# A change to a kernel

A Trainium2 kernel in raw Bass. Each change is traced through the code before it is run; then its result is given, and at the end why.

## The inputs

From the reference program:

~~~python
D_MODEL = 1024
BATCH = 1
SEQ = 512
DEPTH = 2
CHUNK = 64
EPS = 1e-6
NEG_INF = -1e30
ATTN_HEADS = 8
ATTN_KV_HEADS = 2
ATTN_GROUP = ATTN_HEADS // ATTN_KV_HEADS
ATTN_HEAD_DIM = 64
ATTN_WIDTH = ATTN_HEADS * ATTN_HEAD_DIM
ATTN_KV_WIDTH = ATTN_KV_HEADS * ATTN_HEAD_DIM
WINDOW = 128
WINDOW_CHUNKS = WINDOW // CHUNK
BAND = WINDOW_CHUNKS * CHUNK
NUM_BUCKETS = 32
MAX_DISTANCE = 128
POOL_WIDTH = D_MODEL // 2
POOL_WINDOWS = (2, 4, 8, 16)
POOL_GROUPS = len(POOL_WINDOWS)
POOL_GROUP_DIM = POOL_WIDTH // POOL_GROUPS
SSM_WIDTH = D_MODEL
SSM_HEAD_DIM = 64
SSM_HEADS = SSM_WIDTH // SSM_HEAD_DIM
SSM_GROUPS = 4
SSM_HEADS_PER_GROUP = SSM_HEADS // SSM_GROUPS
SSM_STATE = 128
SSM_CONV = 4
SSM_CHUNK = CHUNK
SSM_CONV_DIM = SSM_WIDTH + 2 * SSM_GROUPS * SSM_STATE
N_BRANCHES = 3
IN_WIDTH = sum(IN_SPLITS)
kernel_name = "hybrid_gated_streaming_block"
_drawn_inputs = setup_inputs
def setup_inputs(seed: int = 0) -> dict:
    key = jax.random.key(seed)
    ks = jax.random.split(key, 24)
    f32 = jnp.float32
    def nrm(k, shape, sc):
        return jax.random.normal(k, shape, f32) * sc
    dt0 = jnp.exp(jax.random.uniform(ks[12], (DEPTH, SSM_HEADS), f32, float(np.log(1e-3)), float(np.log(1e-1))))
    return {
        'x': nrm(ks[0], (BATCH, SEQ, D_MODEL), 1.0),
        'c': nrm(ks[1], (BATCH, D_MODEL), 1.0),
        'w_ada': nrm(ks[2], (DEPTH, D_MODEL, 3 * D_MODEL), 0.5 * D_MODEL ** -0.5),
        'b_ada': nrm(ks[3], (DEPTH, 3 * D_MODEL), 0.02),
        'norm_w': 1.0 + nrm(ks[4], (DEPTH, D_MODEL), 0.02),
        'w_in': nrm(ks[5], (DEPTH, D_MODEL, IN_WIDTH), D_MODEL ** -0.5),
        'rel_bias': nrm(ks[6], (NUM_BUCKETS, ATTN_HEADS), 0.5),
        'attn_sinks': nrm(ks[7], (DEPTH, ATTN_HEADS), 1.0),
        'pool_w': nrm(ks[8], (DEPTH, POOL_GROUPS, POOL_GROUP_DIM, POOL_GROUP_DIM), POOL_GROUP_DIM ** -0.5),
        'pool_scale': 1.0 + nrm(ks[9], (DEPTH, POOL_WIDTH), 0.1),
        'conv_w': nrm(ks[10], (DEPTH, SSM_CONV, SSM_CONV_DIM), SSM_CONV ** -0.5),
        'conv_b': nrm(ks[11], (DEPTH, SSM_CONV_DIM), 0.02),
        'dt_bias': dt0 + jnp.log(-jnp.expm1(-dt0)),
        'a_log': jnp.log(jax.random.uniform(ks[13], (DEPTH, SSM_HEADS), f32, 1.0, 16.0)),
        'd_skip': 1.0 + nrm(ks[14], (DEPTH, SSM_HEADS), 0.1),
        'ssm_norm_w': 1.0 + nrm(ks[15], (DEPTH, SSM_WIDTH), 0.02),
        'w_pa': nrm(ks[16], (DEPTH, ATTN_WIDTH, D_MODEL), ATTN_WIDTH ** -0.5),
        'w_pb': nrm(ks[17], (DEPTH, POOL_WIDTH, D_MODEL), POOL_WIDTH ** -0.5),
        'w_pc': nrm(ks[18], (DEPTH, SSM_WIDTH, D_MODEL), SSM_WIDTH ** -0.5),
        'w_out': nrm(ks[19], (DEPTH, D_MODEL, D_MODEL), D_MODEL ** -0.5),
        'final_norm_w': 1.0 + nrm(ks[20], (D_MODEL,), 0.02),
    }
def setup_inputs(seed=0):
    import zlib
    import numpy as np
    out = dict(_drawn_inputs(seed))
    spreads = {}
    factors = {'norm_w': 6.944,
     'rel_bias': 4.758,
     'attn_sinks': 8.0,
     'pool_scale': 4.02,
     'conv_b': 64.0,
     'd_skip': 200.0,
     'ssm_norm_w': 192.149,
     'final_norm_w': 27.304,
     'a_log': 2.864}
    for name, (base, spread) in spreads.items():
        noise = np.random.default_rng([zlib.crc32(name.encode()), seed]).standard_normal(out[name].shape)
        drawn = base * np.exp(spread * noise) if base else spread * noise
        out[name] = __import__('jax').numpy.asarray(drawn.astype(out[name].dtype))
    for name, factor in factors.items():
        out[name] = (out[name] * factor).astype(out[name].dtype)
    return out
~~~

## The kernel

This version passes the check below. Parts that the changes do not touch are left out, as marked.

~~~python
from contextlib import ExitStack
import numpy as np
import concourse.bass as bass
from concourse import mybir
F32 = mybir.dt.float32
F32R = mybir.dt.float32r
ALU = mybir.AluOpType
ACT = mybir.ActivationFunctionType
AX_X = mybir.AxisListType.X
ds = bass.ds
P = 128
SEQ, D, DEPTH = 512, 1024, 2
CHUNK = 64
PAIR = 2 * CHUNK
PAIRS = SEQ // PAIR
KT = D // P
# ... lines 17 to 23 left out
BT_ = PW // P
# ... lines 25 to 33 left out
U_QKV, U_GA, U_Z, U_XBC, U_MIX, U_B, U_C, U_OUT, COUPLES = 0, 3, 5, 9, 17, 29, 37, 45, 49
# ... lines 35 to 37 left out
QUADS = DEPTH * KT // 4
# ... lines 39 to 43 left out
    n = np.abs(rel)
    exact = half // 2
    large = exact + (np.log(np.maximum(n, 1) / exact) / np.log(MAX_DIST / exact) * (half - exact)).astype(np.int32)
    return (rel > 0) * half + np.where(n < exact, n, np.minimum(large, half - 1))
def bucket_onehot():
    hot = np.zeros((BUCKETS, BANDW), np.float32)
# ... lines 50 to 75 stand in the diff
    w_ada_t = w_ada.rearrange("l (k p) n -> l k p n", p=P)
    w_pa_t = w_pa.rearrange("l (k p) n -> l p k n", p=P)
    w_pb_t = w_pb.rearrange("l (k p) n -> l p k n", p=P)
    w_pc_t = w_pc.rearrange("l (k p) n -> l p k n", p=P)
    w_out_t = w_out.rearrange("l (k p) n -> l p k n", p=P)
    pool_w_t = pool_w.rearrange("l g p n -> l p g n")
    x_t = x.rearrange("b (t p) n -> (b p) t n", p=P)
    out_t = out.rearrange("b (t p) n -> (b p) t n", p=P)
    with ExitStack() as ctx:
        def sb(name, shape, dt=F32):
            return ctx.enter_context(nc.sbuf_tensor(name, shape, dt))
        def sem(name):
            return ctx.enter_context(nc.semaphore(name))
# ... lines 89 to 109 left out
        cols = sb("cols", [P, DEPTH, V_ROWS])
        lcol = sb("lcol", [P, V_ROWS + 24 + KT])
        fcol = sb("fcol", [P, 2 * KT])
        mod = sb("mod", [P, DEPTH, 2 * KT])
# ... lines 114 to 116 left out
        sink = sb("sink", [P, DEPTH, HEADS])
        hpar = sb("hpar", [SH, 4, DEPTH])
        dskip = sb("dskip", [P, DEPTH, KT])
# ... lines 120 to 180 left out
        s_yo, s_st, s_stz, s_stu = sem("y_off"), sem("states"), sem("state_zeroed"), sem("state_updated")
        s_yd, s_yu, s_yz, s_ysq = sem("y_diag"), sem("y_combined"), sem("y_gated"), sem("y_squared")
        s_yn, s_y = sem("y_norm_product"), sem("y_normed")
        s_pm = sem("pool_product")
        s_yb32, s_ybh, s_yb = sem("yb_f32"), sem("yb_hi_done"), sem("yb_ready")
        s_ych, s_yc = sem("yc_hi_done"), sem("yc_ready")
# ... lines 187 to 193 stand in the diff
                return buf[:, i]
            return buf[:, ds(i, 1)].rearrange("p a n -> p (a n)")
        def col_at(i):
            return slice(i, i + 1) if isinstance(i, int) else ds(i, 1)
        def tok_at(p):
            return slice(p * PAIR, (p + 1) * PAIR) if isinstance(p, int) else ds(p * PAIR, PAIR)
# ... lines 200 to 203 left out
        stage_v = big[:, 4096:4096 + DEPTH * P].rearrange("p (l n) -> p l n", l=DEPTH)
# ... lines 205 to 210 left out
        ada_acc = tmp[:, 0:DEPTH * 2 * D].rearrange("p (l n) -> p l n", l=DEPTH)
# ... lines 212 to 215 left out
        def _(sp):
            sp.dma_start(stage_e[0:KT, :], c.rearrange("b (a p) -> (b a) p", p=P)).then_inc(s_crow, 16)
            def slabs(q):
                for b in range(4):
                    if q > 0:
                        sp.wait_ge(s_adau[b], q)
                    l, k = divmod(q * 4 + b, KT)
                    sp.dma_start(slab[b], w_ada_t[l, k, :, 0:2 * D]).then_inc(s_ada[b], 16)
            slabs(0)
            for l in range(DEPTH):
                for first, src in ((V_BADA, b_ada), (V_NORM, norm_w), (V_PSC, pool_scale), (V_CB, conv_b),
                                   (V_SNW, ssm_norm_w)):
                    rows = src[l].rearrange("(a p) -> a p", p=P)
                    sp.dma_start(stage_v[first:first + rows.shape[0], l, :], rows).then_inc(s_rows, 16)
                sp.dma_start(stage_v[V_CW:V_CW + CONV * CT, l, :],
                             conv_w[l].rearrange("k (a p) -> (k a) p", p=P)).then_inc(s_rows, 16)
            sp.dma_start(stage_e[KT:2 * KT, :], final_norm_w.rearrange("(a p) -> a p", p=P)).then_inc(s_rows, 16)
            with nc.allow_non_contiguous_dma("three tables of 32 values"):
                for i, src in enumerate((dt_bias, a_log, d_skip)):
                    sp.dma_start(hpar[:, i, :], src.rearrange("l h -> h l")).then_inc(s_small, 16)
            sp.dma_start(sm[:, 0:DEPTH, :], attn_sinks.unsqueeze(0).broadcast_to([P, DEPTH, HEADS])
                         ).then_inc(s_small, 16)
            sp.dma_start(stage_rel, rel_bias).then_inc(s_small, 16)
            sp.dma_start(stage_hot, onehot).then_inc(s_small, 16)
            sp.dma_start(icnt[:, :, :], inv_count.unsqueeze(0).broadcast_to([P, BT_, 16])).then_inc(s_small, 16)
            for q in range(1, QUADS):
                slabs(q)
            sp.wait_ge(s_bndc, 1)
            sp.dma_start(band.rearrange("h (q r) -> h q r", r=BANDW),
                         stage_band.unsqueeze(1).broadcast_to([HEADS, CHUNK, BANDW])).then_inc(s_bndw, 16)
            sp.wait_ge(s_bndw, 16)
            def load(l, u, b, w, col, kt=KT):
                sp.wait_ge(s_split[b], (l * COUPLES + u) * 2)
# ... lines 249 to 262 stand in the diff
                             .rearrange("a p k n -> (a p) k n")).then_inc(s_dtw, 16)
                section(l, U_QKV, 6, w_in_t, COL_Q)
                sp.wait_ge(s_stu, l * 2 * PAIRS)
                for par, half, e in np.ndindex(2, 2, 2):
                    keys = ((1 - half) if par == 0 else half) * CHUNK
                    skew = bass.AP(tensor=band.tensor, offset=band.offset + e * CHUNK * BANDW + CHUNK - 1 + keys,
                                   ap=[[BANDW - 1, CHUNK], [2 * CHUNK * BANDW, BT_], [1, CHUNK]])
                    dst = heads_of(buf_s[par * CHUNK:(par + 1) * CHUNK, :], HEADS, P)
                    sp.dma_start(dst[:, e * BT_:(e + 1) * BT_, half * CHUNK:(half + 1) * CHUNK], skew
                                 ).then_inc(s_bias, 16)
                sp.wait_ge(s_pm, l * PAIRS)
# ... lines 274 to 299 stand in the diff
                filled[0] += 1
                pool.wait_ge(s_c0, filled[0])
            nc.gpsimd.memset(eps[:, :], EPS)
            alone(nc.gpsimd.memset(ident[:, :], 0.0))
            nc.gpsimd.affine_select(out=ident[:, :], in_=ident[:, :], compare_op=ALU.not_equal, fill=1.0,
                                    base=0, pattern=[[-1, P]], channel_multiplier=1).then_inc(s_ident, 1)
# ... lines 306 to 309 left out
            alone(nc.gpsimd.memset(later[:, :], 0.0))
            for par in range(2):
                rows = slice(par * CHUNK, (par + 1) * CHUNK)
                alone(nc.gpsimd.affine_select(out=tri[rows, :], in_=tri[rows, :], compare_op=ALU.is_gt, fill=1.0,
                                              base=0, pattern=[[-1, CHUNK]], channel_multiplier=1))
                alone(nc.gpsimd.affine_select(out=later[rows, rows], in_=later[rows, rows], compare_op=ALU.is_ge,
# ... lines 316 to 327 stand in the diff
                    nc.gpsimd.tensor_tensor(w_lo[:, b, k:k + BT_, :], raw[:, b, k:k + BT_, :],
# ... lines 329 to 348 stand in the diff
                    for m in range(2):
                        split(l, u + 1 + m, 0)
                        split(l, u + 1 + m, 1, BT_)
                section(l, U_B, KT, BT_)
# ... lines 353 to 359 stand in the diff
                pe.wait_ge(s_evac[b], l * COUPLES + u)
                for k in range(kt):
                    if k % BT_ == 0:
                        pe.wait_ge(s_split[b], (l * COUPLES + u) * 2 + (k + BT_) * 2 // kt)
                    if ready is not None:
                        pe.wait_ge(ready, l * KT + k + 1)
# ... lines 366 to 386 left out
            for l in range(DEPTH):
# ... lines 388 to 409 left out
            spread(psC0, rms, 1)
            for l in range(DEPTH):
                pe.wait_ge(s_adau[3], (l + 1) * QUADS // DEPTH)
                for j in range(2 * KT):
                    last = mm(psA[:, l * 2 * KT + j:l * 2 * KT + j + 1], ada_acc[:, l, j * P:(j + 1) * P],
                              ones[:, 0:1])
# ... lines 416 to 422 stand in the diff
                    rows = slice(e * HD, (e + 1) * HD)
                    k_t = qkv[rows, 4, :] if e == kv else k_swap[rows, :]
                    own = 2 * p * CHUNK
                    prev = max(own - CHUNK, 0)
                    q0 = qkv[rows, i, own:own + CHUNK]
                    q1 = qkv[rows, i, own + CHUNK:own + PAIR]
# ... lines 429 to 489 left out
                    pe.wait_ge(s_btk, l * PAIRS + p + 1)
                rows = slice(par * 64, par * 64 + 64)
                for g in range(SG):
                    last = mm(psC[:, g * 256:(g + 1) * 256], buf_b[rows, g * P:(g + 1) * P],
                              buf_r[rows, g * 256:(g + 1) * 256])
                last.then_inc(s_st, 1)
# ... lines 496 to 502 stand in the diff
                        rows = slice(par * 64, par * 64 + 64)
                        c0 = par * 512 + i * 64
                        last = mm(psA[e * 64:(e + 1) * 64, c0:c0 + 64],
                                  buf_x[rows, h * 64:(h + 1) * 64], buf_w[rows, h * 64:(h + 1) * 64])
                last.then_inc(s_yd, 1)
            def pool_mm(l, p):
                pe.wait_ge(s_evac[0], l * COUPLES + U_MIX + p * MIX + 1)
                pe.wait_ge(s_stu, (l * PAIRS + p + 1) * 2)
                mm(psC0, poolw[:, p, :], pooled).then_inc(s_pm, 1)
            def norm_mm(l, p):
                pe.wait_ge(s_ysq, l * PAIRS + p + 1)
                for g in range(SG):
                    for t in range(2):
# ... lines 516 to 522 stand in the diff
                for k in range(KT):
                    for b in range(2):
                        if b == 0:
                            pe.wait_ge(s_h, l * KT + k + 1)
                        mm(main[b][:, :], w_hi[:, b, k, :], h_hi[:, k, :], k == 0, False)
                        mm(main[b][:, :], w_hi[:, b, k, :], h_lo[:, k, :], False, False)
                        last = mm(main[b][:, :], w_lo[:, b, k, :], h_hi[:, k, :], False, k == KT - 1)
                        if k == KT - 1:
                            last.then_inc(s_tile[b], 1)
                pe.wait_ge(s_dts, l + 1)
                for k in range(KT):
                    cut = slice(k * SH, k * SH + P)
                    mm(psC0, dt_hi[:, cut], h_hi[:, k, :], k == 0, False)
# ... lines 536 to 542 stand in the diff
                    pe.wait_ge(s_evac[b], l * COUPLES + U_XBC)
                for t in range(PAIRS):
                    last = nc.tensor.transpose(psC1[:, t * P:(t + 1) * P], qkv[:, 5, t * P:(t + 1) * P], ident[:, :])
                last.then_inc(s_vT, 1)
                pe.wait_ge(s_gsu[1], (l + 1) * (KT // 2))
                for j in range(KT):
# ... lines 549 to 555 stand in the diff
                    nc.tensor.transpose(psC0[:, (PAIRS + t) * SH:(PAIRS + t + 1) * SH],
                                        buf_w[0:SH, 512 + t * P:512 + (t + 1) * P], ident[0:SH, 0:SH])
# ... lines 558 to 564 stand in the diff
                    h_tile(l, u, 0)
                    h_tile(l, u, 1)
                    h_tile(l, u + 1, 0)
                    probs_t(l, p)
                    h_tile(l, u + 1, 1)
                    if p == 0:
# ... lines 571 to 573 left out
                for p in range(PAIRS):
# ... lines 575 to 593 left out
                    if p == 0:
                        pe.wait_ge(s_ya, (l + 1) * PAIRS)
                        pe.wait_ge(s_pw, (l + 1) * 16)
                    tile(l, u + 1, 1, y_hi, y_lo, 0, BT_)
                    pool_mm(l, p)
                    h_tile(l, u + 2, 0)
# ... lines 600 to 616 stand in the diff
                spread(psC0, rms, l + 2)
            for t in range(PAIRS):
                pe.wait_ge(s_fn, t + 1)
                ps = psA if t % 2 == 0 else psB
                if t >= 2:
                    pe.wait_ge(s_fc, t - 1)
# ... lines 623 to 626 left out
        def _(act):
            def f(o, i, func, **kw):
                return nc.scalar.activation(o, i, func, **kw)
            def w_hi_part(l, u, b, kt=KT):
                act.wait_ge(s_tile[b], l * COUPLES + u)
                act.wait_ge(s_raw[b], (l * COUPLES + u) * 16 + 16)
                for k in range(0, kt, BT_):
                    f(w_hi[:, b, k:k + BT_, :], raw[:, b, k:k + BT_, :], ACT.Copy).then_inc(s_hi[b], 2 * BT_ // kt)
            def squares(j, base, l=None, updated=None):
                for b in range(2):
                    if l is not None:
                        w_hi_part(l, j + (U_OUT + 1), b)
                    if updated is not None:
                        act.wait_ge(s_evac[b], updated)
                    act.wait_ge(s_sum, base + j * 2)
# ... lines 642 to 646 left out
            act.wait_ge(s_cT, 1)
            f(fcol[:, 0:KT], main[0][:, 0:KT], ACT.Silu).then_inc(s_cact, 1)
            act.wait_ge(s_small, 16 * N_SMALL)
            f(hpar[:, 3, :], hpar[:, 1, :], ACT.Exp).then_inc(s_ea0, 1)
            for t in range(PAIRS):
                ps = psA if t % 2 == 0 else psB
# ... lines 653 to 666 stand in the diff
                          ).then_inc(s_hhi, 1)
                def evac(u, b, dst, func, kt=KT):
                    w_hi_part(l, u + 1, b, kt)
                    act.wait_ge(s_tile[b], l * COUPLES + u + 1)
                    f(dst, main[b][:, :], func).then_inc(s_evac[b], 1)
# ... lines 672 to 681 left out
                for b in range(2):
                    evac(2, b, qkv[:, 4 + b], ACT.Copy)
                act.wait_ge(s_evac[0], l * COUPLES + 3)
                for e in range(2):
                    act.dma_start(k_swap[e * 64:(e + 1) * 64, :],
# ... lines 687 to 706 stand in the diff
                            w_hi_part(l, p * 2 + (U_XBC + i // 2 + 1), b)
                        act.wait_ge(s_xbc, l * CT + p * 4 + max(i - 1, 0))
                        act.wait_ge(s_tile[b], l * COUPLES + p * 2 + (U_XBC + i // 2 + 1))
                        f(cvb[:, b, :], main[b][:, :], ACT.Identity, bias=lcol[:, ds(p * 4 + (V_CB + i), 1)],
                          scale=lcol[:, ds(p * 4 + (V_CW + (CONV - 1) * CT + i), 1)]).then_inc(s_cv, 1)
                    def conv_silu(i):
                        b = i % 2
                        act.wait_ge(s_evac[b], l * COUPLES + p * 2 + (U_XBC + i // 2 + 1))
                        f(at(xbc, p * 4 + i), cvb[:, b, :], ACT.Silu).then_inc(s_xbc, 1)
                    w_hi_part(l, p * 2 + U_XBC, 1)
# ... lines 717 to 723 left out
                    conv_silu(0)
                    first_tap(2)
                    conv_silu(1)
                    act.wait_ge(s_pT, l * PAIRS + p + 1)
                    f(buf_w, psB[:, :], ACT.Copy).then_inc(s_pTc, 1)
# ... lines 729 to 735 stand in the diff
                        act.wait_ge(s_tile[0], l * COUPLES + u + (2 + m))
                        act.wait_ge(s_evac[1], l * COUPLES + u + (1 + m))
                        f(gate, main[0][:, :], ACT.Sigmoid).then_inc(s_evac[0], 1)
                    w_hi_part(l, u, 1)
                    act.wait_ge(s_diff, l * PAIRS + p + 1)
# ... lines 741 to 761 left out
                    f(g_inv, g_log, ACT.Exp, scale=-0.5).then_inc(s_gseed, 1)
                def gate_tile(u):
                    act.wait_ge(s_tile[0], l * COUPLES + u + 1)
                    act.wait_ge(s_evac[1], l * COUPLES + u)
                    f(gate, main[0][:, :], ACT.Sigmoid).then_inc(s_evac[0], 1)
# ... lines 767 to 788 stand in the diff
                gate_tile(U_OUT - 1)
                w_hi_part(l, U_OUT, 0)
# ... lines 791 to 801 stand in the diff
            for t in range(PAIRS):
                ps = psA if t % 2 == 0 else psB
                act.wait_ge(s_fT, t + 1)
                f(stage_x[:, t, :], ps[:, :], ACT.Copy).then_inc(s_fc, 1)
                act.wait_ge(s_fc, t + 1)
                act.dma_start(out_t[:, t, :], stage_x[:, t, :]).then_inc(s_out, 16)
# ... lines 808 to 814 stand in the diff
                tt(sum_sq, sum_sq, misc[:, b, :], ALU.add).then_inc(s_sum, 1)
                dve.wait_ge(s_sum, base + j * 2 + (b + 1))
            def inverse_root(sems, summed, n, ps):
                dve.wait_ge(summed, n)
                ts_(q_mean, ps[:, 0:4], EPS, None, ALU.add).then_inc(sems[0], 1)
                dve.wait_ge(sems[1], n)
                ch.link(nc.vector.reciprocal(q_inv, q_root))
                ch.link(stt(q_tmp, q_inv, -0.5, q_inv, ALU.mult, ALU.mult))
                ch.link(tt(q_tmp, q_tmp, q_mean, ALU.mult))
                stt(q_inv, q_tmp, 1.5, q_inv, ALU.add, ALU.mult).then_inc(sems[2], 1)
            ch.link(nc.vector.memset(ada_acc, 0.0))
# ... lines 826 to 835 left out
            nc.vector.tensor_copy(cols[:, :, :], psC0[:, 0:2 * P].rearrange("p (l n) -> p l n", l=DEPTH)[:, :, 0:V_ROWS]
# ... lines 837 to 840 left out
            nc.vector.tensor_copy(dskip[:, :, :], psC1[:, 256:256 + 2 * KT].rearrange("p (i l) -> p l i", l=DEPTH))
            for l in range(DEPTH):
# ... lines 843 to 848 left out
            inverse_root(rms, s_stat, 1, psC0)
            use_slabs(QUADS - 1)
            dve.wait_ge(s_adam, DEPTH)
            ch.link(tt(mod[:, :, :], psA[:, 0:DEPTH * 2 * KT].rearrange("p (l n) -> p l n", l=DEPTH),
                       cols[:, :, V_BADA:V_BADA + 2 * KT], ALU.add))
# ... lines 854 to 865 stand in the diff
                            stt(h_tmp[b], at(xT, j * 4 + b), gmod[:, ds(j * 4 + (KT + b), 1)], psC0, ALU.mult,
                                ALU.mult).then_inc(s_h32, 1)
                        if b > 0:
                            dve.wait_ge(s_hhi, l * KT + j * 4 + b)
                            stt(at(h_lo, j * 4 + (b - 1)), h_tmp[b - 1], gmod[:, ds(j * 4 + (b - 1), 1)],
# ... lines 871 to 879 left out
                ch.link(stt(d2, u_, -1.0, e_, ALU.add, ALU.subtract))
                ch.link(nc.vector.reciprocal(e_, u_))
                ch.link(tt(d2, d2, e_, ALU.mult))
                dve.wait_ge(s_dtl, l + 1)
                ch.link(tt(ln, ln, d2, ALU.subtract))
                ch.link(stt(v, v, 0.0, ln, ALU.max, ALU.add))
                ts_(u_, v, hpar[:, 3, ds(l, 1)], None, ALU.mult)
                ch.link(nc.vector.memset(e_[:, 0:CHUNK], 0.0))
                for c_ in range(2 * PAIRS):
                    cut = slice(c_ * CHUNK, (c_ + 1) * CHUNK)
                    last = nc.vector.tensor_tensor_scan(out=acum[:, cut], data0=u_[:, cut], data1=e_[:, 0:CHUNK],
                                                        initial=0.0, op0=ALU.add, op1=ALU.add)
                last.then_inc(s_acum, 1)
                dve.wait_ge(s_ea, l + 1)
                chunk_end = ea[:, :].rearrange("h (c n) -> h c n", n=CHUNK)[:, :, CHUNK - 1]
# ... lines 895 to 901 stand in the diff
                            ).then_inc(s_gsu[b], 1)
                        dve.wait_ge(s_gsu[b], l * (KT // 2) + j + 1)
                dve.wait_ge(s_vT, l + 1)
                vt = psC1.rearrange("p (t n) -> p t n", n=P)
                nc.vector.tensor_copy(v_tok, vt)
# ... lines 907 to 915 left out
                for b in range(2):
                    dve.wait_ge(s_evac[b], l * COUPLES + U_Z)
                def conv_taps(p, i):
                    b = i % 2
                    dve.wait_ge(s_cv, l * CT + p * 4 + (i + 1))
                    for tap in range(CONV - 2, -1, -1):
# ... lines 922 to 925 left out
                        if tap:
                            ch.link(ins)
                        else:
                            ins.then_inc(s_evac[b], 1)
                def attention(p):
                    dve.wait_ge(s_ya, l * PAIRS + p)
                    dve.wait_ge(s_sc, l * PAIRS + p + 1)
                    ch.link(stt(buf_r, psA[:, :], ATT_SCALE, buf_s, ALU.mult, ALU.add))
                    if isinstance(p, int):
                        ch.link(nc.vector.memset(heads_of(buf_r[0:CHUNK, :], HEADS, P)[:, :, CHUNK:P], NEG_INF))
                    ch.link(nc.vector.tensor_reduce(out=sm[:, 0, :], in_=heads_of(buf_r, HEADS, P), axis=AX_X,
                                                    op=ALU.max))
                    ch.link(tt(sm[:, 0, :], sm[:, 0, :], at(sink, l), ALU.max))
                    ts_(sm[:, 1, :], sm[:, 0, :], -1.0, None, ALU.mult)
                    tt(sm[:, 3, :], at(sink, l), sm[:, 0, :], ALU.subtract).then_inc(s_nm, 1)
                    conv_taps(p, 0)
                    dve.wait_ge(s_ex, l * PAIRS + p + 1)
                    ch.link(tt(sm[:, 4, :], sm[:, 2, :], sm[:, 3, :], ALU.add))
                    ch.link(nc.vector.reciprocal(sm[:, 4, :], sm[:, 4, :]))
# ... lines 945 to 951 left out
                    ch.link(tt(buf_r[:, 0:512].rearrange("p (i a q) -> p i a q", i=BT_, a=2),
                               psC0.rearrange("p (a i q) -> p i a q", a=2, i=BT_),
                               qkv[:, 6:10, tok].rearrange("p i (a q) -> p i a q", a=2), ALU.mult))
                    ch.link(nc.vector.tensor_copy(y_hi[:, 0:BT_, tok], heads_of(buf_r[:, 0:512], BT_, PAIR)))
                    tt(y_lo[:, 0:BT_, tok], heads_of(buf_r[:, 0:512], BT_, PAIR), y_hi[:, 0:BT_, tok].bitcast(F32),
# ... lines 957 to 963 stand in the diff
                    tt(heads_of(buf_r, SH, 64), at(dtok[:, 1], p).unsqueeze(2).broadcast_to(per_head),
                       tri[:, :].unsqueeze(1).broadcast_to(per_head), ALU.mult).then_inc(s_R, 1)
                dve.wait_ge(s_ya, (l + 1) * PAIRS)
                seg_rhs(0)
                nc.vector.memset(csum[:, 0:16], 0.0)
# ... lines 969 to 971 left out
                def mix(p):
# ... lines 973 to 976 left out
                    def merge_a(m):
                        dve.wait_ge(s_tile[1], l * COUPLES + u + (2 + m))
                        dve.wait_ge(s_evac[0], l * COUPLES + u + (2 + m))
# ... lines 980 to 999 left out
                    dve.wait_ge(s_xdt, l * PAIRS + p + 1)
                    dve.wait_ge(s_diff, l * PAIRS + p + 1)
                    tt(r_h, x_h, d_h[:, :, CHUNK - 1].unsqueeze(2).broadcast_to(per_head), ALU.mult
                       ).then_inc(s_xds, 1)
                    dve.wait_ge(s_tile[0], l * COUPLES + u + 1)
# ... lines 1005 to 1011 stand in the diff
                    ch.link(stt(pooled, pooled, at(icnt, p)[:, 15:16],
                                main[0][:, :], ALU.mult, ALU.subtract))
                    tt(pooled[:, 0:16], few, main[0][:, 0:16], ALU.subtract).then_inc(s_evac[0], 1)
                    for par in range(2):
                        dve.wait_ge(s_st, l * 2 * PAIRS + p * 2 + (par + 1))
                        ch.link(tt(s_h_, s_h_, at(decb, p * 2 + par).unsqueeze(2).broadcast_to(per_head), ALU.mult))
                        tt(buf_s, buf_s, psC[:, :], ALU.add).then_inc(s_stu, 1)
                        dve.wait_ge(s_stu, l * 2 * PAIRS + p * 2 + (par + 1))
                    if not isinstance(p, int):
                        seg_rhs(p + 1)
                    dve.wait_ge(s_yo, l * 2 * PAIRS + p * 2 + 2)
                    dve.wait_ge(s_Ec, l * PAIRS + p + 1)
                    ch.link(tt(buf_d, buf_d, psB[:, :], ALU.mult))
                    dve.wait_ge(s_yd, l * PAIRS + p + 1)
                    y_d = buf_d.rearrange("p (i a q) -> p i a q", a=2, q=64)
                    ch.link(tt(y_d, y_d, psA[:, :].rearrange("p (a i q) -> p i a q", a=2, q=64), ALU.add))
                    for i in range(KT):
# ... lines 1029 to 1035 left out
                    dve.wait_ge(s_evac[1], l * COUPLES + u + 1)
# ... lines 1037 to 1039 left out
                    merge_a(1)
                    dve.wait_ge(s_gseed, l * PAIRS + p + 1)
                    ch.link(stt(g_tmp, g_inv, -0.5, g_inv, ALU.mult, ALU.mult))
                    stt(g_tmp, psC1, EPS, g_tmp, ALU.add, ALU.mult).then_inc(s_gread, 1)
                    dve.wait_ge(s_gread, l * PAIRS + p + 1)
                    ch.link(stt(g_inv, g_tmp, 1.5, g_inv, ALU.add, ALU.mult))
# ... lines 1046 to 1052 stand in the diff
                    u = m + (U_B, U_C)[branch]
                    n = l * 2 * KT + m + branch * KT
                    dve.wait_ge(s_acc, n)
                    dve.wait_ge(s_tile[1], l * COUPLES + u + 1)
                    dve.wait_ge(s_evac[0], l * COUPLES + u + 1)
                    tt(buf_r[:, 0:512], main[1][:, :], gate, ALU.mult).then_inc(s_evac[1], 1)
                    dve.wait_ge(s_evac[1], l * COUPLES + u + 1)
                    tt(at(merged, m), at(merged, m), buf_r[:, 0:512], ALU.add).then_inc(s_acc, 1)
                def yc_lo(k):
                    dve.wait_ge(s_ych, l * KT + k + 1)
                    stt(at(y_lo, k), at(xbc, k), lcol[:, ds(k + V_SNW, 1)], at(y_hi, k).bitcast(F32), ALU.mult,
                        ALU.subtract).then_inc(s_yc, 1)
# ... lines 1065 to 1086 stand in the diff
                        stt(at(xT, k), main[b][:, :], gmod[:, ds(k + 2 * KT, 1)], at(xT, k), ALU.mult, ALU.add
                            ).then_inc(s_evac[b], 1)
# ... lines 1089 to 1095 stand in the diff
                last.then_inc(s_fn, 1)
_INS = ["x", "c", "w_ada", "b_ada", "norm_w", "w_in", "rel_bias", "attn_sinks", "pool_w", "pool_scale", "conv_w",
        "conv_b", "dt_bias", "a_log", "d_skip", "ssm_norm_w", "w_pa", "w_pb", "w_pc", "w_out", "final_norm_w"]
def kernel(**inputs):
    import concourse.bacc as bacc
    from concourse.bass_utils import run_bass_kernel_spmd
# ... lines 1102 to 1115 left out
~~~

## The check

Each version is built for the chip and then run in the instruction-level simulator with its race detector on. The run must end, and the outputs must be finite and agree with the reference within bounds. A version can fail by a data race, a semaphore race, a deadlock, NaN or inf, wrong values, a read of memory that it has not written, or a refusal by the build. The simulator fills memory that was never written with NaN and refuses most reads of bytes that still belong to an earlier tile.

## Change 1, to the kernel above

~~~diff
--- before.py
+++ after.py
@@ -50,26 +50,13 @@
     b = rel_buckets()
     hot[b, np.arange(len(b))] = 1.0
     return hot
-class Carrier:
+class Chain:
     def __init__(self, eng, sem):
-        self.eng, self.sem = eng, sem
-    def __call__(self):
-        self.eng.sem_inc(self.sem, 1)
-class Chain:
-    def __init__(self, eng, sem, settle):
-        self.eng, self.sem, self.settle, self.base, self.n = eng, sem, settle, 0, 0
+        self.eng, self.sem, self.n = eng, sem, 0
     def link(self, ins):
         ins.then_inc(self.sem, 1)
         self.n += 1
-        self.eng.wait_ge(self.sem, self.base + self.n)
-    def loop(self, count, per):
-        base, n = self.base, self.n
-        self.settle()
-        with self.eng.Fori(0, count) as i:
-            self.base, self.n = base + n + i * per, 0
-            yield i
-            assert self.n == per, (self.n, per)
-        self.base, self.n = base, n + count * per
+        self.eng.wait_ge(self.sem, self.n)
 def build(nc, x, c, w_ada, b_ada, norm_w, w_in, rel_bias, attn_sinks, pool_w, pool_scale, conv_w, conv_b, dt_bias,
           a_log, d_skip, ssm_norm_w, w_pa, w_pb, w_pc, w_out, final_norm_w, onehot, inv_count, band, out):
     w_in_t = w_in.rearrange("l (k p) n -> l p k n", p=P)
@@ -187,7 +174,6 @@
         s_acc, s_mh, s_m = sem("merged_f32"), sem("merged_hi_done"), sem("merged_ready")
         s_fn, s_fT, s_fc, s_out = sem("final_normed"), sem("final_transposed"), sem("final_copied"), sem("out_written")
         s_dve, s_act = sem("dve_chain"), sem("act_chain")
-        s_dwait, s_gwait, s_pwait, s_swait = (sem(f"{n}_waited") for n in ("dve", "gpsimd", "pe", "sp"))
         block = ctx.enter_context(nc.Block())
         def at(buf, i):
             if isinstance(i, int):
@@ -249,14 +235,14 @@
                 sp.dma_start(raw[:, b, 0:kt, :],
                              w[ds(l, 1), :, :, ds(col, P)].rearrange("a p k n -> (a p) k n")).then_inc(s_raw[b], 16)
             def section(l, first, n, w, col):
-                with sp.Fori(0, n // 2) as j:
+                for j in range(0, n // 2):
                     for b in range(2):
                         load(l, first + j, b, w, (j * 2 + b) * P + col)
                         if first == U_Z:
                             sp.wait_ge(s_gsu[b], l * (KT // 2) + j)
                             sp.dma_start(gate_slab[b], w_ada_t[ds(l, 1), ds(j * 2 + b, 1), :, 2 * D:3 * D]
                                          .rearrange("a k p n -> (a k p) n")).then_inc(s_gsl[b], 16)
-            with sp.Fori(0, DEPTH) as l:
+            for l in range(DEPTH):
                 sp.wait_ge(s_dts, l)
                 sp.dma_start(dtraw[:, :].rearrange("p (k n) -> p k n", n=SH),
                              w_in_t[ds(l, 1), :, :, COL_DT:COL_DT + SH]
@@ -274,26 +260,24 @@
                 sp.dma_start(poolw[:, :, :], pool_w_t[ds(l, 1)].rearrange("a p g n -> (a p) g n")).then_inc(s_pw, 16)
                 section(l, U_GA, BT_, w_in_t, COL_GA)
                 sp.wait_ge(s_yc, l * KT)
-                Carrier(sp, s_swait)()
                 section(l, U_Z, KT, w_in_t, COL_Z)
                 section(l, U_XBC, CT, w_in_t, COL_XBC)
-                with sp.Fori(0, PAIRS) as p:
+                for p in range(0, PAIRS):
                     u = p * MIX + U_MIX
                     load(l, u, 0, w_in_t, p * P + COL_U)
                     load(l, u, 1, w_in_t, p * P + COL_GP)
                     for m in range(2):
                         load(l, u + 1 + m, 0, w_in_t, (p * 2 + m) * P + COL_GL)
                         load(l, u + 1 + m, 1, w_pa_t, (p * 2 + m) * P, BT_)
-                with sp.Fori(0, KT) as m:
+                for m in range(0, KT):
                     load(l, m + U_B, 0, w_in_t, m * P + (COL_GL + D))
                     load(l, m + U_B, 1, w_pb_t, m * P, BT_)
-                with sp.Fori(0, KT) as m:
+                for m in range(0, KT):
                     load(l, m + U_C, 0, w_in_t, m * P + (COL_GL + 2 * D))
                     load(l, m + U_C, 1, w_pc_t, m * P)
                 section(l, U_OUT, KT, w_out_t, 0)
         @block.gpsimd
         def _(pool):
-            carry = Carrier(pool, s_gwait)
             filled = [0]
             def alone(ins):
                 ins.then_inc(s_c0, 1)
@@ -316,12 +300,11 @@
                                               fill=1.0, base=0, pattern=[[1, CHUNK]], channel_multiplier=-1))
             pool.sem_inc(s_const, 1)
             alone(nc.gpsimd.memset(sum_sq, 0.0))
-            with pool.Fori(0, KT // 2) as j:
+            for j in range(0, KT // 2):
                 for b in range(2):
                     pool.wait_ge(s_sq, j * 2 + (b + 1))
                     nc.gpsimd.tensor_tensor(sum_sq, sum_sq, misc[:, b, :], ALU.add).then_inc(s_sum, 1)
                     pool.wait_ge(s_sum, j * 2 + (b + 1))
-            carry()
             def split(l, u, b, kt=KT):
                 for k in range(0, kt, BT_):
                     pool.wait_ge(s_hi[b], (l * COUPLES + u) * 2 + (k + BT_) * 2 // kt)
@@ -329,20 +312,19 @@
                                             w_hi[:, b, k:k + BT_, :].bitcast(F32), ALU.subtract
                                             ).then_inc(s_split[b], 2 * BT_ // kt)
             def section(l, first, n, kt1=KT):
-                with pool.Fori(0, n) as j:
+                for j in range(0, n):
                     split(l, first + j, 0)
                     split(l, first + j, 1, kt1)
-            with pool.Fori(0, DEPTH) as l:
+            for l in range(DEPTH):
                 split(l, 0, 0)
                 split(l, 0, 1)
                 pool.wait_ge(s_dtw, l * 16 + 16)
-                carry()
                 nc.gpsimd.tensor_copy(dt_hi[:, 0:KT * SH], dtraw[:, :]).then_inc(s_dth, 1)
                 pool.wait_ge(s_dth, l + 1)
                 nc.gpsimd.tensor_tensor(dt_lo[:, 0:KT * SH], dtraw[:, :], dt_hi[:, 0:KT * SH].bitcast(F32),
                                         ALU.subtract).then_inc(s_dts, 1)
                 section(l, 1, U_MIX - 1)
-                with pool.Fori(0, PAIRS) as p:
+                for p in range(0, PAIRS):
                     u = p * MIX + U_MIX
                     split(l, u, 0)
                     split(l, u, 1)
@@ -353,7 +335,6 @@
                 section(l, U_C, COUPLES - U_C)
         @block.tensor
         def _(pe):
-            carry = Carrier(pe, s_pwait)
             def mm(o, a, b_, start=True, stop=True):
                 return nc.tensor.matmul(o, a, b_, start=start, stop=stop)
             def tile(l, u, b, rhs_hi, rhs_lo, k0=0, kt=KT, ready=None):
@@ -416,7 +397,6 @@
                 last.then_inc(s_adam, 1)
             def scores(l, p):
                 pe.wait_ge(s_nm, l * PAIRS + p)
-                carry()
                 for h in range(HEADS):
                     i, e, kv = h // 2, h % 2, h // GROUP
                     c0 = (e * BT_ + i) * P
@@ -496,7 +476,6 @@
             def y_diag(l, p):
                 pe.wait_ge(s_Ec, l * PAIRS + p + 1)
                 pe.wait_ge(s_W, l * PAIRS + p + 1)
-                carry()
                 for h in range(SH):
                     for par in range(2):
                         i, e = h // 2, h % 2
@@ -516,7 +495,7 @@
                         last = mm(psC1[:, g * P:(g + 1) * P], ones[:, :],
                                   buf_x[:, (2 * g + t) * P:(2 * g + t + 1) * P], t == 0, t == 1)
                 last.then_inc(s_yn, 1)
-            with pe.Fori(0, DEPTH) as l:
+            for l in range(DEPTH):
                 for b in range(2):
                     pe.wait_ge(s_split[b], l * COUPLES * 2 + 2)
                     pe.wait_ge(s_evac[b], l * COUPLES)
@@ -536,7 +515,7 @@
                     mm(psC0, dt_hi[:, cut], h_lo[:, k, :], False, False)
                     last = mm(psC0, dt_lo[:, cut], h_hi[:, k, :], False, k == KT - 1)
                 last.then_inc(s_dtp, 1)
-                with pe.Fori(1, U_XBC) as u:
+                for u in range(1, U_XBC):
                     h_tile(l, u, 0)
                     h_tile(l, u, 1)
                 for b in range(2):
@@ -549,7 +528,6 @@
                     last = mm(psB[:, j:j + 1], gate_acc[:, j * P:(j + 1) * P], ones[:, 0:1])
                 last.then_inc(s_gsm, 1)
                 pe.wait_ge(s_dg, l + 1)
-                carry()
                 for t in range(PAIRS):
                     nc.tensor.transpose(psC0[:, t * SH:(t + 1) * SH], buf_d[0:SH, t * P:(t + 1) * P],
                                         ident[0:SH, 0:SH])
@@ -558,7 +536,6 @@
                 mm(psC0[:, P:2 * P], ones[0:SH, :], buf_d[0:SH, 512:512 + 2 * PAIRS * SH]).then_inc(s_dtT, 1)
                 pe.wait_ge(s_ksw, (l + 1) * 32)
                 pe.wait_ge(s_yu, l * PAIRS)
-                carry()
                 for p in range(PAIRS):
                     u = U_XBC + 2 * p
                     scores(l, p)
@@ -600,17 +577,16 @@
                     norm_mm(l, p)
                     tile(l, u + 2, 1, y_hi, y_lo, 0, BT_)
                 pe.wait_ge(s_yb, (l + 1) * PAIRS)
-                carry()
-                with pe.Fori(U_B, U_C) as u:
+                for u in range(U_B, U_C):
                     h_tile(l, u, 0)
                     tile(l, u, 1, y_hi, y_lo, BT_, BT_)
-                with pe.Fori(U_C, U_OUT) as u:
+                for u in range(U_C, U_OUT):
                     h_tile(l, u, 0)
                     pe.wait_ge(s_yc, (l + 1) * KT)
                     tile(l, u, 1, y_hi, y_lo)
                 h_tile(l, U_OUT, 0, s_m)
                 h_tile(l, U_OUT, 1)
-                with pe.Fori(U_OUT + 1, COUPLES) as u:
+                for u in range(U_OUT + 1, COUPLES):
                     h_tile(l, u, 0)
                     h_tile(l, u, 1)
                 sum_squares((l + 2) * KT)
@@ -653,14 +629,14 @@
                 act.wait_ge(s_xT, t + 1)
                 f(xT[:, :, t * P:(t + 1) * P], ps[:, :].rearrange("p (k n) -> p k n", n=P), ACT.Copy).then_inc(s_xc, 1)
             act.wait_ge(s_xc, PAIRS)
-            with act.Fori(0, KT // 2) as j:
+            for j in range(0, KT // 2):
                 squares(j, 0)
             seed(rms, 1)
             act.wait_ge(s_bndw, 16)
-            with act.Fori(0, DEPTH) as l:
+            for l in range(DEPTH):
                 for b in range(2):
                     w_hi_part(l, 0, b)
-                with act.Fori(0, KT // 4) as j:
+                for j in range(0, KT // 4):
                     for b in range(4):
                         act.wait_ge(s_h32, l * KT + j * 4 + b + 1)
                         f(at(h_hi, j * 4 + b), h_tmp[b], ACT.Identity, bias=gmod[:, ds(j * 4 + b, 1)]
@@ -687,20 +663,20 @@
                                   qkv[(1 - e) * 64:(2 - e) * 64, 4, :]).then_inc(s_ksw, 16)
                 act.wait_ge(s_acum, l + 1)
                 f(ea[:, :], buf_r[0:SH, 512:1024], ACT.Exp).then_inc(s_ea, 1)
-                with act.Fori(0, BT_ // 2) as j:
+                for j in range(0, BT_ // 2):
                     for b in range(2):
                         evac(j + U_GA, b, at(qkv, j * 2 + (6 + b)), ACT.Silu)
                 def evac_z(j, b):
                     act.wait_ge(s_tile[b], l * COUPLES + j + (U_Z + 1))
                     f(at(zs, j * 2 + b), main[b][:, :], ACT.Silu).then_inc(s_evac[b], 1)
-                with act.Fori(0, KT // 2 - 1) as j:
+                for j in range(0, KT // 2 - 1):
                     for b in range(2):
                         w_hi_part(l, j + (U_Z + 1), b)
                         evac_z(j, b)
                 w_hi_part(l, U_XBC, 0)
                 for b in range(2):
                     evac_z(KT // 2 - 1, b)
-                with act.Fori(0, PAIRS) as p:
+                for p in range(0, PAIRS):
                     def first_tap(i):
                         b = i % 2
                         if i < 3:
@@ -729,7 +705,7 @@
                     first_tap(3)
                     conv_silu(2)
                     conv_silu(3)
-                with act.Fori(0, PAIRS) as p:
+                for p in range(0, PAIRS):
                     u = p * MIX + U_MIX
                     def sigmoid(m):
                         w_hi_part(l, u + (2 + m), 0)
@@ -767,22 +743,22 @@
                 def yc_hi(k):
                     f(at(y_hi, k), at(xbc, k), ACT.Copy, scale=lcol[:, ds(k + V_SNW, 1)]).then_inc(s_ych, 1)
                 w_hi_part(l, U_B, 1, BT_)
-                with act.Fori(0, BT_) as m:
+                for m in range(0, BT_):
                     gate_tile(m + U_B)
                     w_hi_part(l, m + (U_B + 1), 0)
                     act.wait_ge(s_y, (l + 1) * PAIRS)
                     yc_hi(m)
                     w_hi_part(l, m + (U_B + 1), 1, BT_)
-                with act.Fori(BT_, KT - 1) as m:
+                for m in range(BT_, KT - 1):
                     gate_tile(m + U_B)
                     w_hi_part(l, m + (U_B + 1), 0)
                     w_hi_part(l, m + (U_B + 1), 1, BT_)
                 gate_tile(U_C - 1)
                 for b in range(2):
                     w_hi_part(l, U_C, b)
-                with act.Fori(BT_, KT) as k:
+                for k in range(BT_, KT):
                     yc_hi(k)
-                with act.Fori(0, KT - 1) as m:
+                for m in range(0, KT - 1):
                     gate_tile(m + U_C)
                     for b in range(2):
                         w_hi_part(l, m + (U_C + 1), b)
@@ -791,11 +767,11 @@
                 def merged_hi(k):
                     act.wait_ge(s_acc, l * 2 * KT + k + (KT + 1))
                     f(at(h_hi, k), at(merged, k), ACT.Copy).then_inc(s_mh, 1)
-                with act.Fori(0, KT - 1) as k:
+                for k in range(0, KT - 1):
                     merged_hi(k)
                 w_hi_part(l, U_OUT, 1)
                 merged_hi(KT - 1)
-                with act.Fori(0, KT // 2 - 1) as j:
+                for j in range(0, KT // 2 - 1):
                     squares(j, (l + 1) * KT, l, l * COUPLES + j + (U_OUT + 1))
                 squares(KT // 2 - 1, (l + 1) * KT, None, (l + 1) * COUPLES)
                 seed(rms, l + 2)
@@ -808,7 +784,7 @@
             act.wait_ge(s_out, 16 * PAIRS)
         @block.vector
         def _(dve):
-            ch = Chain(dve, s_dve, Carrier(dve, s_dwait))
+            ch = Chain(dve, s_dve)
             tt, ts_, stt = nc.vector.tensor_tensor, nc.vector.tensor_scalar, nc.vector.scalar_tensor_tensor
             def add_squares(j, b, base):
                 dve.wait_ge(s_sq, base + j * 2 + (b + 1))
@@ -854,12 +830,12 @@
             gain = mod[:, :, KT:2 * KT]
             stt(gain, gain, 1.0, cols[:, :, V_NORM:V_NORM + KT], ALU.add, ALU.mult).then_inc(s_mod, 1)
             dve.wait_ge(s_mod, 1)
-            for l in ch.loop(DEPTH, 113):
+            for l in range(DEPTH):
                 nc.vector.tensor_copy(lcol[:, 0:V_ROWS], at(cols, l))
                 nc.vector.tensor_copy(gmod[:, 0:2 * KT], at(mod, l))
                 ch.link(nc.vector.tensor_copy(gskip, at(dskip, l)))
                 dve.wait_ge(rms[3], l + 1)
-                for j in ch.loop(KT // 4, 0):
+                for j in range(KT // 4):
                     dve.wait_ge(s_h, l * KT + j * 4)
                     for b in range(5):
                         if b < 4:
@@ -895,7 +871,7 @@
                 tt(dg, ident[0:SH, 0:SH].unsqueeze(1).broadcast_to([SH, 2 * PAIRS, SH]),
                    chunk_end.unsqueeze(2).broadcast_to([SH, 2 * PAIRS, SH]), ALU.mult).then_inc(s_dg, 1)
                 ch.link(nc.vector.memset(gate_acc, 0.0))
-                for j in ch.loop(KT // 2, 0):
+                for j in range(KT // 2):
                     for b in range(2):
                         dve.wait_ge(s_gsl[b], (l * (KT // 2) + j) * 16 + 16)
                         stt(gate_acc, gate_slab[b], fcol[:, ds(j * 2 + b, 1)], gate_acc, ALU.mult, ALU.add
@@ -957,7 +933,7 @@
                        ALU.subtract).then_inc(s_ya, 1)
                 dve.wait_ge(s_bias, (l + 1) * 128)
                 attention(0)
-                for p in ch.loop(PAIRS - 1, 15):
+                for p in range(PAIRS - 1):
                     attention(p + 1)
                 per_head = [P, SH, 64]
                 def seg_rhs(p):
@@ -1005,7 +981,6 @@
                     ch.link(nc.vector.tensor_tensor_scan(out=csum[:, 16:16 + SEQ], data0=main[0][:, :],
                                                          data1=csum[:, 0:1].broadcast_to([P, SEQ]), initial=0.0,
                                                          op0=ALU.add, op1=ALU.add))
-                    ch.settle()
                     ch.link(tt(pooled, csum[:, 16:16 + SEQ], csum[:, ds(16 - (2 << p), SEQ)], ALU.subtract))
                     few = sm[:, 0:2, :].rearrange("p a h -> p (a h)")
                     ch.link(tt(few, pooled[:, 0:16], at(icnt, p), ALU.mult))
@@ -1046,7 +1021,7 @@
                     y_p = xbc[:, 0:KT, tok].rearrange("p (g t) n -> p g t n", t=2)
                     tt(y_p, y_p, heads_of(g_inv, SG, P).unsqueeze(2).broadcast_to([P, SG, 2, P]), ALU.mult
                        ).then_inc(s_y, 1)
-                for p in ch.loop(PAIRS - 1, 10):
+                for p in range(PAIRS - 1):
                     mix(p)
                 mix(PAIRS - 1)
                 def merge(branch, m):
@@ -1065,22 +1040,21 @@
                 def merged_lo(k):
                     dve.wait_ge(s_mh, l * KT + k + 1)
                     tt(at(h_lo, k), at(merged, k), at(h_hi, k).bitcast(F32), ALU.subtract).then_inc(s_m, 1)
-                with dve.Fori(0, BT_) as m:
+                for m in range(0, BT_):
                     merge(0, m)
                     yc_lo(m)
-                with dve.Fori(BT_, KT) as m:
+                for m in range(BT_, KT):
                     merge(0, m)
-                with dve.Fori(BT_, KT) as k:
+                for k in range(BT_, KT):
                     yc_lo(k)
-                with dve.Fori(0, KT - 1) as m:
+                for m in range(0, KT - 1):
                     merge(1, m)
-                with dve.Fori(0, KT - 1) as k:
+                for k in range(0, KT - 1):
                     merged_lo(k)
                 merge(1, KT - 1)
                 merged_lo(KT - 1)
                 ch.link(nc.vector.memset(sum_sq, 0.0))
-                ch.settle()
-                with dve.Fori(0, KT // 2) as j:
+                for j in range(0, KT // 2):
                     for b in range(2):
                         dve.wait_ge(s_tile[b], l * COUPLES + j + (U_OUT + 1))
                         k = j * 2 + b
@@ -1089,7 +1063,7 @@
                         add_squares(j, b, (l + 1) * KT)
                 inverse_root(rms, s_stat, l + 2, psC0)
             dve.wait_ge(rms[3], DEPTH + 1)
-            with dve.Fori(0, PAIRS) as t:
+            for t in range(0, PAIRS):
                 for k in range(KT):
                     last = stt(zs[:, k, tok_at(t)], xT[:, k, tok_at(t)], fcol[:, KT + k:KT + k + 1],
                                psC0[:, tok_at(t)], ALU.mult, ALU.mult)
~~~

### Trace

1. Hunks in order.
- `Carrier` goes. `Chain` loses `settle`, `base` and `loop`, and `link` now waits for the plain count `self.n`.
- Semaphores `s_dwait`, `s_gwait`, `s_pwait`, `s_swait` go, with every `carry()` and `ch.settle()`.
- SP: `Fori` becomes `range` in `section`, the layer loop and the U_MIX, U_B and U_C loads (`raw`, `gate_slab`).
- GpSimd: `range` for the squares loop, `section`, layers and pairs (`s_sum`, `s_split`).
- PE: `range` for layers and for the U ranges (`s_tile`, `s_evac`).
- ACT: `range` for all `j`, `p`, `m`, `k`, `l` loops.
- DVE: `ch.loop` becomes `range` for layers (113 links), the `h` loop (0), the gate slabs (0), attention (15) and mix (10); `Fori` becomes `range` for the merges, output and final.
- No shape, bank or tile allocation changes. What changes everywhere is the Python type of `l`, `j`, `p`, `m`, `k`, `u`: a loop register value before, an `int` now.

2. Chain counts. Before, link number n in trip i waited on `base + n + i * per`; now `self.n` runs on through the unrolled trace. Both increment once and wait for the running total. In mix the printed links are: the scan, `pooled`, `few`, `stt(pooled...)` (4), `s_h_` for par 0 and 1 (2), `buf_d` and `y_d` (2), `g_tmp` and `g_inv` (2), total 10, equal to the old constant. Trip 0 adds 10, trip 2 ends at 30, and `mix(PAIRS - 1)` ends at 40. Closed by `self.eng.wait_ge(self.sem, self.n)`, since the same engine issues and waits in order.

3. Removed semaphores. Does any remaining line wait on `s_dwait`, `s_gwait`, `s_pwait` or `s_swait`? Their only printed users are the constructors `Carrier(...)`, all deleted, and `Carrier` only did `sem_inc`. No printed wait loses its producer. Sections left out cannot use the old names without being changed in the diff. Waits ahead of each `carry()`, such as `pe.wait_ge(s_nm, l * PAIRS + p)`, remain.

4. Index helpers with ints. `at(buf, i)` returns `buf[:, i]` for an int, a form already used by `mix(PAIRS - 1)`. `ds(l, 1)` with a plain number takes one element. `csum[:, ds(16 - (2 << p), SEQ)]`: p = 0 gives 14, p = 1 gives 12, p = 2 gives 8, p = 3 gives 0; the last end is 512, inside the scan's end 528. Window sizes 2, 4, 8, 16 match. `tok_at(2)` gives 256:384. `w_in_t[ds(l, 1), ...]` keeps its leading dimension for the `rearrange`. These close.

5. Semaphore totals across loops. `section(l, U_Z, KT, ...)` runs j = 0..3, b = 0..1, with `sp.wait_ge(s_gsu[b], l * (KT // 2) + j)`: 0, 1, 2, 3 in layer 0 and 4..7 in layer 1. The DVE increments `s_gsu[b]` once per j, so 4 per layer. PE `range(1, U_XBC)` covers 1..8, as before. The ACT loops over `m` cover 0..3 and then 4..6, followed by `gate_tile(U_C - 1)`. All agree with the old `Fori` bounds.

6. The type of `p` is itself tested in two printed, unchanged lines on the DVE. The first is in `attention(p)`:
`if isinstance(p, int): ch.link(nc.vector.memset(heads_of(buf_r[0:CHUNK, :], HEADS, P)[:, :, CHUNK:P], NEG_INF))`.
Before, only `attention(0)` had an int; `ch.loop(PAIRS - 1, 15)` gave a register value, so `attention(p + 1)` skipped it. Now `range(PAIRS - 1)` gives 0, 1, 2 and `p + 1` = 1, 2, 3 are ints. What does the memset hide? It covers rows 0:64 and columns 64:128. For pair 0 `prev = max(own - CHUNK, 0)` shows that there is no earlier chunk. By `keys = ((1 - half) if par == 0 else half) * CHUNK`, par 0, half 1 is a query half whose band has keys = 0, and par 1, half 1 has keys = 64.

7. Is the masked block real data for pair 1? With `own` = 128, `prev` = 64, which is a valid earlier chunk. The rows are partitions (queries or keys according to the left-out matmul), but the block is masked only because pair 0 lacks `prev`; the register version left it live for pairs 1 to 3. The added memset therefore removes valid scores for 3 of 4 pairs in both layers. The softmax stays finite, because the sink and the other half remain. The link count also rises from 15 to 16, but no assertion checks it any more. This is a wrong-value fault if the run reaches its end.

8. The second test is in `mix(p)`:
`if not isinstance(p, int): seg_rhs(p + 1)`.
Before, the trips p = 0, 1, 2 of `ch.loop(PAIRS - 1, 10)` had register values and issued `seg_rhs(1)`, `seg_rhs(2)`, `seg_rhs(3)`, while `mix(PAIRS - 1)` had the int 3 and skipped it. Now all four calls carry ints, so the condition is false every time. The only call left is `seg_rhs(0)` before the loop.

9. What does `seg_rhs` carry? It writes `heads_of(buf_r, SH, 64)` from `dtok[:, 1]` and `tri`, then `.then_inc(s_R, 1)`. Before: 1 + 3 = 4 increments per layer, 8 over the kernel. Now: 1 per layer, 2 over the kernel. The per-pair semaphores beside it follow one form, for example `pe.wait_ge(s_Ec, l * PAIRS + p + 1)` and `pe.wait_ge(s_W, l * PAIRS + p + 1)`. The wait on `s_R` itself lies in left-out lines; its producer count of 4 per layer fits `l * PAIRS + p + 1`. A consumer must be gated per pair, because `buf_r` is rewritten by `tt(r_h, x_h, ...)` with `s_xds` in every mix.

10. Run layer 0. `seg_rhs(0)`: `s_R` = 1. Pair 0 passes with threshold 1, and DVE mix(0) runs through `s_st`, `s_yo`, `s_yd`. Pair 1: the consumer of the segment right-hand side needs `s_R` >= 2. The DVE goes on to mix(1), where it waits for `dve.wait_ge(s_yo, 0 * 8 + 1 * 2 + 2)` = 4 and `dve.wait_ge(s_yd, 2)`. `s_yd` is raised after `y_diag`, which waits for `s_Ec` >= 2 and `s_W` >= 2, products of the segment work of pair 1. Nothing after `mix(0)` in the DVE's stream raises `s_R` until layer 1's `seg_rhs(0)`, which lies behind mix(1). The consumer waits for the DVE, the DVE for the consumer: a cycle.

11. Could a race appear first? The missing `seg_rhs` only removes a writer of `buf_r`, and its reader stays behind its wait. The added memset in `attention` sits between linked DVE instructions: `ch.link(stt(buf_r...))` before it, the `tensor_reduce` after its own link. The Trainium skill notes that a same-engine read after write needs a semaphore; the link provides it. The memset stays in SBUF and is ordered.

12. Weighing. Two faults come from `isinstance(p, int)`. The extra mask spoils pairs 1 to 3 but is judged only when outputs are compared. The lost `seg_rhs(1..3)` starves `s_R` at pair 1 of layer 0 on every schedule, so the run should stop there before any output is compared. The exact `s_R` wait is not printed, the one uncertainty; without it the fallback would be wrong values. The forecast is a hang.

Verdict before the run: it deadlocks (chance of passing: 2 in 100).

### Result

The version deadlocked.

~~~text
DeadlockException: Deadlock detected!
simulate(): machine quiescent with 7 timeline(s) still parked — deadlock:
  Core 0: DVE waits for PE, PE waits for DVE.
  Core 0: DVE is stuck at I-9879 (EventSemaphore, just before kernel.py:959): x_tokens (Sem186) is 1 and must be >= 2. PE I-2869 (Matmult, kernel.py:436) would add 1, but comes 10 instructions after I-2859, where PE is stuck; 6 more instructions would add to it.
  Core 0: PE is stuck at I-2859 (EventSemaphore, just before kernel.py:339): seg_rhs (Sem183) is 1 and must be >= 2. DVE I-10566 (TensorTensor, kernel.py:940) would add 1, but comes 395 instructions after I-9879, where DVE is stuck.
  Core 0: SP is stuck at I-223 (DMACopy, kernel.py:235): w_split0 (Sem102) is 42 and must be >= 44. PL I-782 (TensorTensor, kernel.py:311) would add 1, but PL is stuck at it; 153 more instructions would add to it.
  Core 0: ACT is stuck at I-8259 (EventSemaphore, just before kernel.py:605): seg_sums (Sem184) is 1 and must be >= 2. PE I-2861 (Matmult, kernel.py:339) would add 1, but comes 2 instructions after I-2859, where PE is stuck; 6 more instructions would add to it.
  Core 0: PL is stuck at I-782 (TensorTensor, kernel.py:311): w_hi_done0 (Sem104) is 42 and must be >= 43. ACT I-8266 (Activation, kernel.py:605) would add 1, but comes 5 instructions after I-8259, where ACT is stuck; 153 more instructions would add to it.
~~~

## Trying a fix

Steps 8 to 10 found it: PE I-2859 sees `seg_rhs` (Sem183) at 1, needing 2, while DVE I-9879 needs `x_tokens` (Sem186) at 2. The repair must restore three `seg_rhs(p + 1)` calls, and confine the mask of steps 6 and 7 to pair 0.

~~~diff
--- before.py
+++ after.py
@@ -908,5 +908,5 @@
                     dve.wait_ge(s_sc, l * PAIRS + p + 1)
                     ch.link(stt(buf_r, psA[:, :], ATT_SCALE, buf_s, ALU.mult, ALU.add))
-                    if isinstance(p, int):
+                    if p == 0:
                         ch.link(nc.vector.memset(heads_of(buf_r[0:CHUNK, :], HEADS, P)[:, :, CHUNK:P], NEG_INF))
                     ch.link(nc.vector.tensor_reduce(out=sm[:, 0, :], in_=heads_of(buf_r, HEADS, P), axis=AX_X,
@@ -993,5 +993,5 @@
                         tt(buf_s, buf_s, psC[:, :], ALU.add).then_inc(s_stu, 1)
                         dve.wait_ge(s_stu, l * 2 * PAIRS + p * 2 + (par + 1))
-                    if not isinstance(p, int):
+                    if p < PAIRS - 1:
                         seg_rhs(p + 1)
                     dve.wait_ge(s_yo, l * 2 * PAIRS + p * 2 + 2)
~~~

Pairs 0, 1 and 2 again call `seg_rhs(p + 1)` and pair 3 does not, so `s_R` rises four times per layer. The mask is issued only for pair 0, as before the change. The index helpers take ints, a form `attention(0)` and `mix(PAIRS - 1)` already used. The remaining risk is a similar type test in left-out lines, or an ordering that a removed carrier supplied; both look unlikely. The run should pass. Chance of passing: 91 in 100.

The patched version passed the check.

The run confirms that the two tests together end the deadlock and give outputs within bounds; the patched version was not run on a chip. The patch cures the fault by restoring the increments of `s_R`. It keeps every `range` loop and gives up no part of the change. Neither hunk was run alone, so the need for `if p == 0:` rests on the code; the printed lines show no other place to mend.

## Why change 1 failed

The deciding rule is in the code: an `isinstance` test runs when the kernel is built and chooses which increments exist. Before the change, the non-int loop value of `ch.loop` kept `seg_rhs(p + 1)` in the traced body and the mask out of it.

A chip would hang too, since the next increment of `s_R` stands in the DVE's own stream, behind the wait at which the DVE is parked; not run there.

The trace in hindsight. Steps 8 to 10 decided it: `s_R` stops at 1 while pair 1 needs 2.

Step 10, "it waits for `dve.wait_ge(s_yo, 0 * 8 + 1 * 2 + 2)` = 4", is false for the stop: DVE never gets that far, it is parked at x_tokens, 1 of 2. Step 6, "half 1 is a query half", is false: `tensor_reduce` over `AX_X` makes the columns keys, so half 1 is 64 key columns. That also answers step 7's "queries or keys": rows are queries. Step 1, "What changes everywhere is the Python type", is false for `p` on PE, where `for p in range(PAIRS):` already stood before the change.

Steps 9 and 10 guessed the left-out `s_R` wait; the message confirms it. The second fault, the mask put on pairs 1 to 3, was in the failing version but hidden by the hang: layer 0's masks were written before `mix` began, but no output was compared. The patched version lacks it through `if p == 0:`.

To carry over. When runtime loops are unrolled into Python `range`, search the body and its helpers for tests on the type of the index, such as `isinstance(p, int)`, and recount for each trip the instructions and semaphore increments they switch on or off.
